# Attention stage: second-half weight combination of the sample steps moved from the Vector engine to GpSimd

A Trainium2 kernel in raw Bass, reviewed for correctness before it was run.

## The reference

~~~python
import math
import jax, jax.numpy as jnp
from jax import lax
import numpy as np
D_MODEL = 1024
BATCH = 1
SEQ = 256
DEPTH = 1
DEC_BATCH = 1
DEC_SEQ = 2048
PAST_LEN = 128
N_ATTN_HEADS = 4
QK_DIM = 64
V_DIM = 2 * QK_DIM
ATTN_WIDTH = N_ATTN_HEADS * V_DIM
QK_WIDTH = N_ATTN_HEADS * 2 * QK_DIM
N_FOURIER_GROUPS = 4
FOURIER_GROUP_DIM = 128
FOURIER_WIDTH = N_FOURIER_GROUPS * FOURIER_GROUP_DIM
MIX_WIDTH = ATTN_WIDTH + FOURIER_WIDTH
IN_WIDTH = 2 * QK_WIDTH + ATTN_WIDTH + FOURIER_WIDTH
D_FF = -(-8 * D_MODEL // (3 * 256)) * 256
ROPE_THETA = 10000.0
Q_BLOCK = 128
LN_EPS = 1e-5
ALPHA = (2 * DEPTH) ** 0.25
BETA = (8 * DEPTH) ** -0.25
N_MOD = 6
kernel_name = 'hymba_fnet_diffattn_deepnorm_encoder'
def _layer_norm(x):
    xf = x.astype(jnp.float32)
    mu = xf.mean(-1, keepdims=True)
    var = jnp.square(xf - mu).mean(-1, keepdims=True)
    return ((xf - mu) * lax.rsqrt(var + LN_EPS)).astype(x.dtype)
def _rms_norm(x):
    xf = x.astype(jnp.float32)
    return (xf * lax.rsqrt(jnp.mean(xf * xf, -1, keepdims=True) + LN_EPS)).astype(x.dtype)
def _rope_tables(seq):
    inv = ROPE_THETA ** (-jnp.arange(0, QK_DIM, 2, dtype=jnp.float32) / QK_DIM)
    ang = jnp.arange(seq, dtype=jnp.float32)[:, None] * inv[None, :]
    return jnp.cos(ang), jnp.sin(ang)
def _apply_rope(x, cos, sin):
    c = cos[None, :, None, None, :]
    s = sin[None, :, None, None, :]
    x1, x2 = jnp.split(x.astype(jnp.float32), 2, axis=-1)
    return jnp.concatenate([x1 * c - x2 * s, x2 * c + x1 * s], axis=-1).astype(x.dtype)
def _diff_attention(q, k, v, lam):
    b, s = q.shape[0], q.shape[1]
    nb = s // Q_BLOCK
    scale = QK_DIM ** -0.5
    qb = q.reshape(b, nb, Q_BLOCK, N_ATTN_HEADS, 2, QK_DIM).transpose(1, 0, 2, 3, 4, 5)
    def block(qi):
        sc = jnp.einsum('bqhcd,bkhcd->bhcqk', qi, k, preferred_element_type=jnp.float32) * scale
        p = jax.nn.softmax(sc, axis=-1)
        w = p[:, :, 0] - lam * p[:, :, 1]
        return jnp.einsum('bhqk,bkhd->bqhd', w.astype(v.dtype), v)
    o = lax.map(block, qb)
    return o.transpose(1, 0, 2, 3, 4).reshape(b, s, N_ATTN_HEADS, V_DIM)
def _fourier_mix(u, w_f):
    b, s, _ = u.shape
    ug = u.reshape(b, s, N_FOURIER_GROUPS, FOURIER_GROUP_DIM).astype(jnp.float32)
    f = jnp.fft.fft2(ug, axes=(1, 3), norm='ortho').real.astype(u.dtype)
    return jnp.einsum('bsgc,gcd->bsgd', f, w_f).reshape(b, s, FOURIER_WIDTH)
def _layer(x, c, l, w_ada, b_ada, w_in, lambda_q1, lambda_k1, lambda_q2, lambda_k2, subln_g,
           w_fourier, w_out, ln1_g, ln1_b, w_gate, w_up, w_down, ln2_g, ln2_b):
    b, s, _ = x.shape
    lambda_init = 0.8 - 0.6 * math.exp(-0.3 * l)
    mod = jnp.einsum('bd,de->be', jax.nn.silu(c), w_ada[l]) + b_ada[l]
    sh1, sc1, g1, sh2, sc2, g2 = jnp.split(mod[:, None, :], N_MOD, axis=-1)
    h = _layer_norm(x) * (1 + sc1) + sh1
    proj = jnp.einsum('bsd,de->bse', h, w_in[l])
    q, k, v, u = jnp.split(proj, [QK_WIDTH, 2 * QK_WIDTH, 2 * QK_WIDTH + ATTN_WIDTH], axis=-1)
    cos, sin = _rope_tables(s)
    q = _apply_rope(q.reshape(b, s, N_ATTN_HEADS, 2, QK_DIM), cos, sin)
    k = _apply_rope(k.reshape(b, s, N_ATTN_HEADS, 2, QK_DIM), cos, sin)
    v = v.reshape(b, s, N_ATTN_HEADS, V_DIM)
    lam = (jnp.exp(jnp.sum(lambda_q1[l].astype(jnp.float32) * lambda_k1[l].astype(jnp.float32)))
           - jnp.exp(jnp.sum(lambda_q2[l].astype(jnp.float32) * lambda_k2[l].astype(jnp.float32)))
           + lambda_init)
    o = _diff_attention(q, k, v, lam)
    o = _rms_norm(o) * subln_g[l] * (1 - lambda_init)
    f = _fourier_mix(u, w_fourier[l])
    mixed = jnp.concatenate([o.reshape(b, s, ATTN_WIDTH), f], axis=-1)
    mix_out = jnp.einsum('bse,ed->bsd', mixed, w_out[l])
    x = _layer_norm(ALPHA * x + (1 + g1) * mix_out) * ln1_g[l] + ln1_b[l]
    h = _layer_norm(x) * (1 + sc2) + sh2
    a = jax.nn.silu(jnp.einsum('bsd,df->bsf', h, w_gate[l])) * jnp.einsum('bsd,df->bsf', h, w_up[l])
    ffn = jnp.einsum('bsf,fd->bsd', a, w_down[l])
    x = _layer_norm(ALPHA * x + (1 + g2) * ffn) * ln2_g[l] + ln2_b[l]
    return x
def setup_inputs(seed: int = 0) -> dict:
    key = jax.random.key(seed)
    ks = jax.random.split(key, 24)
    nrm = lambda k, shape, s: jax.random.normal(k, shape, jnp.float32) * s
    w_in = nrm(ks[4], (DEPTH, D_MODEL, IN_WIDTH), D_MODEL ** -0.5)
    v_scale = jnp.concatenate([jnp.ones((2 * QK_WIDTH,), jnp.float32),
                               jnp.full((ATTN_WIDTH,), BETA, jnp.float32),
                               jnp.ones((FOURIER_WIDTH,), jnp.float32)])
    w_in = w_in * v_scale
    return {
        'x_prompt': nrm(ks[0], (BATCH, SEQ, D_MODEL), 1.0),
        'x_sample': nrm(ks[1], (DEC_BATCH, DEC_SEQ, D_MODEL), 1.0),
        'c_prompt': nrm(ks[2], (BATCH, D_MODEL), 1.0),
        'c_sample': nrm(ks[3], (DEC_BATCH, D_MODEL), 1.0),
        'w_ada': nrm(ks[5], (DEPTH, D_MODEL, N_MOD * D_MODEL), 0.1 * D_MODEL ** -0.5),
        'b_ada': nrm(ks[6], (DEPTH, N_MOD * D_MODEL), 0.01),
        'w_in': w_in,
        'lambda_q1': nrm(ks[7], (DEPTH, QK_DIM), 0.1),
        'lambda_k1': nrm(ks[8], (DEPTH, QK_DIM), 0.1),
        'lambda_q2': nrm(ks[9], (DEPTH, QK_DIM), 0.1),
        'lambda_k2': nrm(ks[10], (DEPTH, QK_DIM), 0.1),
        'subln_g': 1.0 + nrm(ks[11], (DEPTH, V_DIM), 0.02),
        'w_fourier': nrm(ks[12], (DEPTH, N_FOURIER_GROUPS, FOURIER_GROUP_DIM, FOURIER_GROUP_DIM), FOURIER_GROUP_DIM ** -0.5),
        'w_out': nrm(ks[13], (DEPTH, MIX_WIDTH, D_MODEL), BETA * MIX_WIDTH ** -0.5),
        'ln1_g': 1.0 + nrm(ks[14], (DEPTH, D_MODEL), 0.02),
        'ln1_b': nrm(ks[15], (DEPTH, D_MODEL), 0.02),
        'w_gate': nrm(ks[16], (DEPTH, D_MODEL, D_FF), BETA * D_MODEL ** -0.5),
        'w_up': nrm(ks[17], (DEPTH, D_MODEL, D_FF), BETA * D_MODEL ** -0.5),
        'w_down': nrm(ks[18], (DEPTH, D_FF, D_MODEL), BETA * D_FF ** -0.5),
        'ln2_g': 1.0 + nrm(ks[19], (DEPTH, D_MODEL), 0.02),
        'ln2_b': nrm(ks[20], (DEPTH, D_MODEL), 0.02),
    }
def reference(x_prompt, x_sample, c_prompt, c_sample, w_ada, b_ada, w_in, lambda_q1, lambda_k1,
              lambda_q2, lambda_k2, subln_g, w_fourier, w_out, ln1_g, ln1_b, w_gate, w_up, w_down,
              ln2_g, ln2_b):
    y_prompt = x_prompt
    y_sample = x_sample
    for l in range(DEPTH):
        y_prompt = _layer(y_prompt, c_prompt, l, w_ada, b_ada, w_in, lambda_q1, lambda_k1, lambda_q2,
                          lambda_k2, subln_g, w_fourier, w_out, ln1_g, ln1_b, w_gate, w_up, w_down,
                          ln2_g, ln2_b)
        y_sample = _layer(y_sample, c_sample, l, w_ada, b_ada, w_in, lambda_q1, lambda_k1, lambda_q2,
                          lambda_k2, subln_g, w_fourier, w_out, ln1_g, ln1_b, w_gate, w_up, w_down,
                          ln2_g, ln2_b)
    return (y_prompt, y_sample)
_drawn_inputs = setup_inputs
def setup_inputs(seed=0):
    import zlib
    import numpy as np
    out = dict(_drawn_inputs(seed))
    spreads = {}
    factors = {'lambda_q1': 31.712,
     'lambda_k1': 49.64,
     'lambda_q2': 24.467,
     'lambda_k2': 38.392,
     'subln_g': 61.69,
     'ln1_g': 23.651,
     'ln1_b': 23.459,
     'ln2_g': 23.545,
     'ln2_b': 24.214,
     'w_gate': 4.852,
     'w_up': 4.733,
     'w_down': 4.731}
    for name, (base, spread) in spreads.items():
        noise = np.random.default_rng([zlib.crc32(name.encode()), seed]).standard_normal(out[name].shape)
        drawn = base * np.exp(spread * noise) if base else spread * noise
        out[name] = __import__('jax').numpy.asarray(drawn.astype(out[name].dtype))
    for name, factor in factors.items():
        out[name] = (out[name] * factor).astype(out[name].dtype)
    return out
~~~

## The kernel before

This version passed the check below.

Parts that the change does not touch are left out, as marked.

~~~python
from contextlib import ExitStack
import math
import concourse.bass as bass
from concourse import mybir
F32 = mybir.dt.float32
F32R = mybir.dt.float32r
ALU = mybir.AluOpType
ACT = mybir.ActivationFunctionType
AX_X = mybir.AxisListType.X
P = 128
D = 1024
KD = D // P
PROMPT, SAMPLE = 256, 2048
PT, ST = PROMPT // P, SAMPLE // P
NT = PT + ST
HEADS, QK, MAPS = 4, 64, 2
GROUPS = 4
WIDTH = 2048
MOD = 6 * D
FF = 2816
FT = FF // P
EPS = 1e-5
F32_MAX = 3.4028234663852886e38
ALPHA = 2 ** 0.25
LAMBDA_INIT = 0.8 - 0.6
BLOCK_TILES = 6
SH1, SC1, G1, SH2, SC2, G2 = range(6)
class Scope:
# ... lines 29 to 32 left out
    def sb(self, name, shape, dt=F32):
        return self.ctx.enter_context(self.nc.sbuf_tensor(f"{self.tag}_{name}", shape, dt))
    def ps(self, name, shape, dt=F32):
        return self.ctx.enter_context(self.nc.psum_tensor(f"{self.tag}_{name}", shape, dt))
    def sem(self, name):
        self.sems.append(self.nc.alloc_semaphore(f"{self.tag}_{name}"))
# ... lines 39 to 65 left out
def w_in_piece(n):
    return n % KD, slice(n // KD * 512, (n // KD + 1) * 512)
LATER = (SH2 * D, SC2 * D, G1 * D, G2 * D)
def project(nc, keep, x, cT, w_ada, b_ada, lam_in, mod_rows, w_in, w_hi, rope, qs_d, ks_d, v_d, up_d, fold_d, b0_d, mid_d, q_landed, k_first, stored):
    with ExitStack() as ctx:
        s = Scope(nc, ctx, "proj")
        NCH = 4
# ... lines 73 to 98 left out
        RING = len(wa)
# ... lines 100 to 118 left out
        PIECES = 4 * KD
# ... lines 120 to 128 left out
        HALVES = 4 * len(LATER)
        SPLIT_AHEAD, NARROW = 18, 12
        ORDER = list(range(PT, NT)) + list(range(PT))
# ... lines 132 to 141 left out
        def _(sp):
            def load_ada(u):
# ... lines 144 to 147 left out
                part = LATER[u // 4] + u // 2 % 2 * 512
                rows = slice(u % 2 * (D // 2), (u % 2 + 1) * (D // 2))
                sp.dma_start(ada[:], w_ada[rows, part:part + 512].rearrange("(k p) c -> p k c", p=P)).then_inc(ada_landed, 16)
            def load_x(t):
# ... lines 152 to 156 left out
            def load_attention():
                sp.wait_ge(qk_stored, 64 * ST)
                sp.wait_ge(chunk_done[0], NT)
                for i in range(4):
                    for part in range(2):
                        at = 4 * (i // 2) + i % 2 * 2
                        keys = slice(PROMPT + i % 2 * D, PROMPT + (i % 2 + 1) * D)
                        sp.dma_start(w_hi[part * QK:(part + 1) * QK, at:at + 2, 0:512].bitcast(F32),
                                     ks_d[0, part, i // 2][:, keys].rearrange("c (q t) -> c q t", q=2)).then_inc(k_first[i], 16)
                sp.wait_ge(chunk_done[1], NT)
                load_queries(sp, w_hi, qs_d, 0, q_landed)
            def store_qk(t):
                sp.wait_ge(qklo_done, t + 1)
                cols = slice(ORDER[t] * P, (ORDER[t] + 1) * P)
                for n, dram in ((0, qs_d), (1, ks_d)):
                    for part, tile in ((0, qk_hi), (1, qk_lo)):
# ... lines 173 to 352 left out
        def _(pe):
# ... lines 354 to 362 left out
            def products(c, k, slot):
                cols = slice(c * 512, (c + 1) * 512)
                nc.tensor.matmul(acc[:, c, :], h_hi[:, slot, k, :], w_hi[:, k, cols], start=(k == 0), stop=False)
                nc.tensor.matmul(acc[:, c, :], h_hi[:, slot, k, :], w_lo[:, k, cols], start=False, stop=False)
# ... lines 367 to 436 left out
        def _(dve):
# ... lines 438 to 502 left out
            def take_sums(n):
                dve.wait_ge(sums_done, n + 1)
                at = slice(4 * (n % 2), 4 * (n % 2) + 4)
                out = (keep["mod"][:, (2 + n // 2) * KD:(3 + n // 2) * KD, :][:, at, :] if n < 4
                       else gate_cols[:, n // 2 - 2, :, at].rearrange("p r k -> p k r"))
# ... lines 508 to 589 left out
SAMPLE_STEPS = HEADS * ST
STEPS = SAMPLE_STEPS + PT
QUADS = SAMPLE_STEPS // 4 + PT
LAST_STEP = STEPS + 9
def is_prompt(N):
    return N >= SAMPLE_STEPS
def quad_of(N):
    return N // 4 if N < SAMPLE_STEPS else SAMPLE_STEPS // 4 + N - SAMPLE_STEPS
def last_of(m):
    return 4 * m + 3 if 4 * m < SAMPLE_STEPS else SAMPLE_STEPS + m - SAMPLE_STEPS // 4
def w_items(N):
    return 2 if is_prompt(N) else 4
def half_place(N, mp, h):
    return 2 * SAMPLE_STEPS * MAPS + (N - SAMPLE_STEPS) * MAPS + mp if is_prompt(N) else 2 * MAPS * N + 2 * mp + h
def summed_at(m):
    if m < SAMPLE_STEPS // 4:
        return range(4 * m + 6, 4 * m + 10)
    return range(SAMPLE_STEPS + 6 + m - SAMPLE_STEPS // 4, SAMPLE_STEPS + 7 + m - SAMPLE_STEPS // 4)
def turned_in(m):
    return summed_at(m)[-1] + 1
# ... lines 610 to 613 left out
def ring_order():
    place = {}
    for N in range(LAST_STEP):
        C = N - 2
# ... lines 618 to 629 left out
def load_queries(sp, w_hi, qs_d, m, landed):
    head, pair = divmod(m, ST // 2)
    cols = slice(PROMPT + pair * 2 * P, PROMPT + (pair + 1) * 2 * P)
    for form in range(2):
        for part in range(2):
            rows = slice((part ^ form) * QK, (part ^ form) * QK + QK)
            i = 4 * (m % 2) + 2 * form
            sp.dma_start(w_hi[rows, i:i + MAPS, 512:768].bitcast(F32),
                         qs_d[head, part].rearrange("m c t -> c m t")[:, :, cols]).then_inc(landed[m % 2], 16)
def attention(nc, keep, w_hi, q_landed, k_first, left, qs_d, ks_d, v_d, att_d, ahead, up_d, tab_p, w_f, chan):
    with ExitStack() as ctx:
        s = Scope(nc, ctx, "att")
        SC = QK ** -0.5
        HALF = ST // 2 * P
# ... lines 644 to 648 left out
        v_p = v_s[:, 0, 0:PT * HEADS, :].rearrange("p (t h) c -> p t h c", t=PT)
        e0 = s.sb("e0", [P, 3, ST * P])
        e1 = s.sb("e1", [P, 2, ST * P])
        w = s.sb("w", [P, 2, ST, 512])
        w_p = e1[:, :, HALF:].rearrange("p m (k q) -> p m k q", q=PROMPT)
        peak = s.sb("peak", [P, 2, MAPS, 8])
        sums = s.sb("sums", [P, 2, 2, MAPS])
        total = s.sb("total", [P, 2, MAPS, 4])
        ratio = s.sb("ratio", [P, 2, 8])
        coef = s.sb("coef", [P, 2, 4])
        scaled = s.sb("scaled", [P, 4])
# ... lines 660 to 671 left out
        f_hi, f_lo = w_hi[:, 0:2, 3 * 512:], w_hi[:, 2:4, 3 * 512:]
        sc = s.ps("sc", [P, 3, HALF])
        ring = s.ps("ring", [P, 4, P])
        o = s.ps("o", [P, 512])
# ... lines 676 to 679 left out
        s_done, peak_done, exp_done = s.sem("s_done"), s.sem("peak_done"), s.sem("exp_done")
        ratio_done, w_done, w2_done = s.sem("ratio_done"), s.sem("w_done"), s.sem("w2_done")
        ring_full, ring_read = s.sem("ring_full"), s.sem("ring_read")
        sum_done, osum_done, y2_done = s.sem("sum_done"), s.sem("osum_done"), s.sem("y2_done")
# ... lines 684 to 686 left out
        block = ctx.enter_context(nc.Block())
        def live(N):
            return 0 <= N < STEPS
        def halves_of(N):
            return 1 if is_prompt(N) else 2
        def projection_stored(eng):
            qk_stored, v_stored, up_stored, fold_stored, mid_stored, gates_stored = left
# ... lines 694 to 702 left out
        def _(sp):
# ... lines 704 to 718 left out
            def load_prompt():
                sp.wait_ge(s_done, half_place(ST * 3, 0, 0))
                for part in range(2):
                    for form in range(2):
                        rows = slice((part ^ form) * QK, (part ^ form) * QK + QK)
                        for mp in range(MAPS):
                            sp.dma_start(w_hi[rows, 4 * mp:4 * mp + HEADS, form * PROMPT:(form + 1) * PROMPT].bitcast(F32),
# ... lines 726 to 731 left out
            for part in range(2):
                rows = slice(part * QK, (part + 1) * QK)
                for mp in range(MAPS):
                    sp.dma_start(k_p[rows, mp].bitcast(F32), ks_d[:, part, mp].rearrange("h c t -> c h t")[:, :, 0:PROMPT]).then_inc(p_landed, 16)
            for N in range(LAST_STEP + 1):
                if N < SAMPLE_STEPS and N % 2 and N // 2 + 2 < SAMPLE_STEPS // 2:
                    load_q(N // 2 + 2)
                if N == ST - 1 or N == 2 * ST - 1:
# ... lines 740 to 753 left out
                for m in quads_with(lambda m: turned_in(m) + 3, N):
                    sp.wait_ge(*split_of(m))
                    for part, tile in ((0, f_hi), (1, f_lo)):
                        src = tile[:, m % 2, :].bitcast(F32)
                        if is_prompt(last_of(m)):
                            i = 2 * (last_of(m) - SAMPLE_STEPS)
                            sp.dma_start(att_d[part, i:i + 2].rearrange("h c t -> c h t")[:, :, 0:PROMPT],
                                         src.rearrange("p (h t) -> p h t", h=2)).then_inc(stored[m % 2], 16)
                        else:
                            head, quarter = divmod(m, ST // 4)
                            cols = slice(PROMPT + quarter * 512, PROMPT + (quarter + 1) * 512)
                            sp.dma_start(att_d[part, head][:, cols], src).then_inc(stored[m % 2], 16)
            for i in range(2):
# ... lines 767 to 769 left out
        def _(pe):
            def scores(N, mp, h):
                x = half_place(N, mp, h)
                if x >= 3:
                    pe.wait_ge(exp_done, x - 2)
                if is_prompt(N):
                    if N == SAMPLE_STEPS and mp == 0:
                        pe.wait_ge(p_landed, 16 * 12)
                    for i in range(2):
                        head = 2 * (N - SAMPLE_STEPS) + i
                        for t in range(PT):
                            tokens = slice(t * P, (t + 1) * P)
                            dst = sc[:, x % 3, (2 * i + t) * PROMPT:(2 * i + t + 1) * PROMPT]
                            nc.tensor.matmul(dst, q_p(0, mp, head)[:, tokens], k_p[:, mp, head, :], start=True, stop=False)
                            m = nc.tensor.matmul(dst, q_p(1, mp, head)[:, tokens], k_p[:, mp, head, :], start=False, stop=True)
                else:
                    if N == 0:
                        pe.wait_ge(k_first[2 * mp + h], 32)
                    if mp == 0 and h == 0:
                        if N % 2 == 0:
                            pe.wait_ge(q_landed[N // 2 % 2], 64 * (N // 4 + 1))
                        if N and N % ST == 0:
                            pe.wait_ge(k_landed[N // ST % 2], 64 * ((N // ST + 1) // 2))
                    tokens = slice(N % 2 * P, (N % 2 + 1) * P)
                    for c in range(2):
                        dst = sc[:, x % 3, c * 512:(c + 1) * 512]
# ... lines 796 to 805 left out
            def turn_weights(C, item):
                if item == 0:
                    pe.wait_ge(w_done, C + 1)
                if item == w_items(C) // 2:
                    pe.wait_ge(w2_done, C + 1)
                turn((C, item), [e0[:, C % 3, kt * P:(kt + 1) * P] for kt in range(4 * item, 4 * item + 4)])
            def sum_values(m, chunk):
                if chunk == 0:
                    N = last_of(m)
                    pe.wait_ge(ring_read, place[N, w_items(N) - 1] + 1)
                    if m:
                        pe.wait_ge(osum_done, m)
                    if is_prompt(N):
                        pe.wait_ge(vp_landed, 16)
                    elif m % (ST // 4) == 0:
                        head = m // (ST // 4)
                        pe.wait_ge(v_landed[head % 2], 16 * (head // 2 + 1))
                if is_prompt(last_of(m)):
                    i, t = divmod(chunk, PT)
                    head = 2 * (last_of(m) - SAMPLE_STEPS) + i
                    ins = nc.tensor.matmul(o[:, i * PROMPT:(i + 1) * PROMPT], v_p[:, t, head, :], w_p[:, m % 2, chunk, :],
                                           start=(t == 0), stop=(t == PT - 1))
# ... lines 828 to 834 left out
            for N in range(LAST_STEP):
                C = N - 2
                for g in range(4):
                    if live(N) and g % 2 < halves_of(N):
                        scores(N, g // 2, g % 2)
                    if live(C) and g < w_items(C):
                        turn_weights(C, g)
                    for m in range(QUADS):
# ... lines 843 to 851 left out
        def _(act):
            def take(key):
                act.wait_ge(ring_full, place[key] + 1)
            def store_weights(C, item):
                take((C, item))
                m = quad_of(C)
                if m >= 2 and not is_prompt(C) and C % 4 == 0 and item == 0:
                    act.wait_ge(sum_done, m - 1)
                if is_prompt(C):
                    dst = w_p[:, m % 2, 2 * item:2 * item + 2, :].rearrange("p k (t q) -> p t k q", t=PT)
                    src = ring[:].rearrange("p (t k) q -> p t k q", t=PT)
                else:
                    dst = w[:, m % 2, 4 * item:4 * item + 4, C % 4 * P:(C % 4 + 1) * P]
                    src = ring[:]
                nc.scalar.activation(dst, src, ACT.Copy).then_inc(ring_read, 1)
            def exponential(N, mp, h):
                x = half_place(N, mp, h)
                act.wait_ge(peak_done, 2 * N + mp + 1)
                if N >= 2 and mp and h == 0:
                    act.wait_ge(w2_done, N - 1)
                e = e1[:, N % 2] if mp else e0[:, N % 3]
                bias = peak[:, N % 2, mp, 4:8]
                if is_prompt(N):
                    act.wait_ge(bound_done, quad_of(N) - 1)
                    for i in range(4):
                        cols = slice(i * PROMPT, (i + 1) * PROMPT)
                        m = nc.scalar.activation(e[:, cols], sc[:, x % 3, cols], ACT.Exp, bias=bias[:, i:i + 1], scale=SC,
                                                 accum_out=total[:, quad_of(N) % 2, mp, i:i + 1])
                else:
                    m = nc.scalar.activation(e[:, h * HALF:(h + 1) * HALF], sc[:, x % 3, :], ACT.Exp, bias=bias[:, 0:1], scale=SC,
                                             accum_out=sums[:, N % 2, h, mp:mp + 1])
                m.then_inc(exp_done, 1)
            for N in range(LAST_STEP):
                C = N - 2
                for g in range(4):
                    for m in quads_with(turned_in, N) if g == 0 else ():
                        act.wait_ge(sum_done, m + 1)
                        if m >= 2:
                            act.wait_ge(ring_full, place["y", m - 2] + 1)
                        nc.scalar.activation(o_sum[:, m % 2, :], o[:], ACT.Copy).then_inc(osum_done, 1)
                    for m in quads_with(turned_in, N) if g == 1 else ():
                        take(("y", m))
                        if m >= 2:
                            act.wait_ge(zs_done, m - 1)
                        nc.scalar.activation(y[:, m % 2, :, :], ring[:], ACT.Copy, scale=keep["lam_scale"][:, 0:1]).then_inc(ring_read, 1)
                    for m in quads_with(lambda m: turned_in(m) + 2, N) if g == 3 else ():
                        take(("z", m))
                        if m >= 2:
                            act.wait_ge(*split_of(m - 2))
                        nc.scalar.activation(f_raw[:, m % 2, :], ring[:], ACT.Copy, scale=keep["subln_g"][:, 0:1]).then_inc(ring_read, 1)
                    E, mp, h = (N, 0, g - 2) if g >= 2 else (N - 1, 1, g)
                    if live(E) and h < halves_of(E):
                        exponential(E, mp, h)
                    if live(C) and g < w_items(C):
                        store_weights(C, g)
        @block.gpsimd
        def _(pool):
            pool.wait_ge(ready, 1)
            def bounds(m):
                pool.wait_ge(ratio_done, last_of(m) + 1)
                if m >= 4:
                    pool.wait_ge(var_done, m - 3)
                pool.drain()
                nc.gpsimd.tensor_tensor(scaled[:], total[:, m % 2, 0, :], keep["lam_scale"][:].to_broadcast([P, 4]), ALU.mult)
                pool.drain()
                both = scaled[:].unsqueeze(1).to_broadcast([P, 2, 4])
                nc.gpsimd.tensor_tensor(bound_t[:], both, coef[:], ALU.mult)
                pool.drain()
                nc.gpsimd.tensor_tensor(bound[:, m % 4], bound_t[:], both, ALU.mult).then_inc(bound_done, 1)
            def squares(m):
                pool.wait_ge(ring_read, place["y", m] + 1)
                if m:
                    pool.wait_ge(var_done, m)
                nc.gpsimd.tensor_tensor(y2[:], y[:, m % 2], y[:, m % 2], ALU.mult).then_inc(y2_done, 1)
            def rescale(m):
                slot = m % 2
                pool.wait_ge(var_done, m + 1)
                nc.gpsimd.tensor_tensor(rstd[:, slot], var[:, slot], halves[:], ALU.pow)
                pool.drain()
                nc.gpsimd.tensor_tensor(rstd[:, slot], rstd[:, slot], flag[:, slot], ALU.mult)
                pool.drain()
                if m >= 2:
                    pool.wait_ge(ring_full, place["z", m - 2] + 1)
                nc.gpsimd.tensor_tensor(z[:, slot], y[:, slot], rstd[:, slot].unsqueeze(2).to_broadcast([P, 4, P]),
                                        ALU.mult).then_inc(zs_done, 1)
            def split_out(m):
                pool.wait_ge(ring_read, place["z", m] + 1)
                if m >= 2:
                    pool.wait_ge(stored[m % 2], 32 * (m // 2))
                nc.gpsimd.tensor_copy(f_hi[:, m % 2, :], f_raw[:, m % 2, :])
                pool.drain()
                nc.gpsimd.tensor_tensor(f_lo[:, m % 2, :], f_raw[:, m % 2, :], f_hi[:, m % 2, :].bitcast(F32),
                                        ALU.subtract).then_inc(flo_done, 1)
            for N in range(LAST_STEP + 1):
                for m in quads_with(lambda m: turned_in(m) + 1, N):
                    rescale(m)
                for m in quads_with(lambda m: turned_in(m) + 3, N):
                    if not is_late(m):
                        split_out(m)
                for m in quads_with(lambda m: last_of(m) + 1, N):
                    bounds(m)
                for m in quads_with(turned_in, N):
                    if not is_late(m):
                        squares(m)
        @block.vector
        def _(dve):
            projection_stored(dve)
            nc.vector.memset(halves[:], -0.5)
            nc.vector.memset(coef[:, 0, :], EPS)
            nc.vector.memset(coef[:, 1, :], F32_MAX).then_inc(ready, 1)
            def highest(N, mp, h):
                x = half_place(N, mp, h)
                dve.wait_ge(s_done, x + 1)
                if is_prompt(N):
                    nc.vector.reduce_max(peak[:, N % 2, mp, 0:4], sc[:, x % 3, :].rearrange("p (i k) -> p i k", k=PROMPT), AX_X)
                else:
                    nc.vector.reduce_max(peak[:, N % 2, mp, h:h + 1], sc[:, x % 3, :], AX_X)
            def negate(N, mp):
                dve.drain()
                at_n = peak[:, N % 2, mp]
                if is_prompt(N):
                    nc.vector.tensor_scalar(at_n[:, 4:8], at_n[:, 0:4], -SC, None, ALU.mult).then_inc(peak_done, 1)
                else:
                    nc.vector.tensor_scalar(at_n[:, 4:5], at_n[:, 0:1], at_n[:, 1:2], -SC, ALU.max, ALU.mult).then_inc(peak_done, 1)
            def ratios(B):
                slot, m = B % 2, quad_of(B)
                dve.wait_ge(exp_done, half_place(B, 1, halves_of(B) - 1) + 1)
                if is_prompt(B):
                    nc.vector.reciprocal(ratio[:, slot, 4:8], total[:, m % 2, 1, :])
                    dve.drain()
                    nc.vector.scalar_tensor_tensor(ratio[:, slot, 0:4], ratio[:, slot, 4:8], keep["neg_lam"][:, 0:1],
                                                   total[:, m % 2, 0, :], ALU.mult, ALU.mult).then_inc(ratio_done, 1)
                else:
                    if B % 4 == 0 and m >= 2:
                        dve.wait_ge(bound_done, m - 1)
                    at_b = total[:, m % 2, :, B % 4]
                    nc.vector.tensor_tensor(at_b, sums[:, slot, 0, :], sums[:, slot, 1, :], ALU.add)
                    dve.drain()
                    nc.vector.reciprocal(ratio[:, slot, 4:5], at_b[:, 1:2])
                    dve.drain()
                    nc.vector.tensor_scalar(ratio[:, slot, 0:1], ratio[:, slot, 4:5], at_b[:, 0:1],
                                            keep["neg_lam"][:, 0:1], ALU.mult, ALU.mult).then_inc(ratio_done, 1)
                dve.drain()
            def weigh(B, half):
                if is_prompt(B):
                    parts = [(slice(i * PROMPT, (i + 1) * PROMPT), i) for i in (2 * half, 2 * half + 1)]
                else:
                    parts = [(slice(half * HALF, (half + 1) * HALF), 0)]
                for cols, i in parts:
                    m = nc.vector.scalar_tensor_tensor(e0[:, B % 3, cols], e1[:, B % 2, cols], ratio[:, B % 2, i:i + 1],
                                                       e0[:, B % 3, cols], ALU.mult, ALU.add)
                m.then_inc((w_done, w2_done)[half], 1)
            def variance(m):
                slot = m % 2
                if is_late(m):
                    dve.wait_ge(ring_read, place["y", m] + 1)
                    nc.vector.tensor_tensor(y2[:], y[:, slot], y[:, slot], ALU.mult)
                    dve.drain()
                else:
                    dve.wait_ge(y2_done, m + 1)
                dve.wait_ge(bound_done, m + 1)
                if m >= 2:
                    dve.wait_ge(zs_done, m - 1)
                nc.vector.tensor_reduce(square[:, slot], y2[:], AX_X, ALU.add)
                dve.drain()
                nc.vector.tensor_tensor(flag[:, slot], square[:, slot], bound[:, m % 4, 1, :], ALU.is_le)
                nc.vector.scalar_tensor_tensor(var[:, slot], square[:, slot], 1.0 / P, bound[:, m % 4, 0, :], ALU.mult, ALU.add)
                dve.drain()
                nc.vector.tensor_scalar(var[:, slot], var[:, slot], 1e-30, None, ALU.max).then_inc(var_done, 1)
            def split_out(m):
                dve.wait_ge(ring_read, place["z", m] + 1)
                dve.wait_ge(stored[m % 2], 32 * (m // 2))
                nc.vector.tensor_copy(f_hi[:, m % 2, :], f_raw[:, m % 2, :])
                dve.drain()
                nc.vector.tensor_tensor(f_lo[:, m % 2, :], f_raw[:, m % 2, :], f_hi[:, m % 2, :].bitcast(F32),
                                        ALU.subtract).then_inc(flo_late, 1)
            for N in range(LAST_STEP + 1):
                if live(N):
                    highest(N, 0, 0)
                if live(N - 2):
                    weigh(N - 2, 1)
                if live(N):
                    if not is_prompt(N):
                        highest(N, 0, 1)
                    negate(N, 0)
                if live(N - 1):
                    ratios(N - 1)
                if live(N):
                    highest(N, 1, 0)
                if live(N - 1):
                    weigh(N - 1, 0)
                if live(N):
                    if not is_prompt(N):
                        highest(N, 1, 1)
                    negate(N, 1)
                for m in quads_with(turned_in, N):
                    variance(m)
                for m in quads_with(lambda m: turned_in(m) + 3, N):
                    if is_late(m):
                        split_out(m)
FFN_ORDER = list(range(PT, NT)) + list(range(PT))
OPERANDS = 7
H_B11, H_T2, H_T3, H_B21, H_T4, H_T1, H_B22 = range(OPERANDS)
CHUNKS = PT + 4 * 4
PROMPT_SET = -1
def chunk_place(i):
    return (PROMPT_SET, i) if i < PT else divmod(i - PT, 4)
def last_chunk(part):
    return PT - 1 if part == PROMPT_SET else PT + 4 * part + 3
def first_bank(part):
    return 0 if part % 2 else 4
def fourier_to_end(nc, keep, ahead, x, fold_d, b0_d, mid_d, up_d, tab_p, tab_s, signs, att_d, w_out, mod_rows, ln1_g, ln1_b, x1_d, h7_d,
                   total_d, w_gu, w_dn, ln2_g, ln2_b, y):
    with ExitStack() as ctx:
        s = Scope(nc, ctx, "tail")
        W = GROUPS * P
        rounded = s.sb("rounded", [P, 35840], F32R)
        plain = s.sb("plain", [P, 17408])
        def cut(at, dims, names, **sizes):
            n = math.prod(sizes.values()) * dims
            return rounded[:, at:at + n].rearrange(f"p ({names} z) -> p {names} z", **sizes)
        def cut_plain(at, dims, names, **sizes):
            n = math.prod(sizes.values()) * dims
            return plain[:, at:at + n].rearrange(f"p ({names} z) -> p {names} z", **sizes)
        op_hi, op_lo = cut(0, W, "i", i=3), cut(1536, W, "i", i=3)
# ... lines 1077 to 1130 left out
        BLOCKS, TILES, PARTS = NT // BLOCK_TILES, BLOCK_TILES, FT // 2
        PAIRS = TILES // 2
        HALF = PAIRS * P
        BANKS = 2 * TILES
        CHUNKS7 = OPERANDS * PAIRS
        RINGS = (6, 8, 8)
        DOWN_ORDER = (0, 2, 1, 3, 4, 5)
        A_ORDER = ((0, 0), (1, 0), (1, 1), (0, 1))
        w_hi, w_lo = cut(0, 512, "j", j=OPERANDS), cut(3584, 512, "j", j=OPERANDS)
        dn_hi, dn_lo = cut(7168, D, "i", i=2), cut(9216, D, "i", i=2)
        h_hi, h_lo = ([cut(first if j == 0 else rest + (j - 1) * 4 * HALF, HALF, "k", k=4) for j in range(OPERANDS)]
                      for first, rest in ((32768, 11264), (34304, 20480)))
        a_hi, a_lo = cut(29696, HALF, "i c", i=2, c=2), cut(31232, HALF, "i c", i=2, c=2)
        spare = cut_plain(7168, 512, "i", i=2)
        norm_g, norm_b = plain[:, 0:D], plain[:, D:2 * D]
        raw = cut_plain(2048, 512, "i h", i=2, h=2)
        io = cut_plain(4096, D, "i", i=2)
        both, less = plain[:, 6144:6656], plain[:, 6656:7168]
        up, sil = cut_plain(7168, HALF, "i c", i=2, c=2), cut_plain(8704, HALF, "i c", i=2, c=2)
        total = cut_plain(10240, D, "j", j=TILES)
        gate2 = x1_n
# ... lines 1152 to 1202 left out
        LAST = NT - TILES
# ... lines 1204 to 1224 left out
        def _(sp):
# ... lines 1226 to 1330 left out
            def finish(n):
                j = DOWN_ORDER[n]
                for half in range(2):
                    cols = slice(half * 512, (half + 1) * 512)
                    sp.wait_ge(y_done, LAST + 2 * n + half + 1)
                    sp.dma_start(y[FFN_ORDER[LAST + j]][:, cols], total[:, j, cols]).then_inc(y_stored, 16)
# ... lines 1337 to 1400 left out
            def step(b, part, G):
                F = 2 * G
# ... lines 1403 to 1413 left out
                down_weights(part, G)
                if not is_last(b, part):
                    weights(F + 2)
                if G == 1:
                    store_sums(NT - 2)
                    rows_of_the_norm()
                if closes(part) and not is_last(b, part):
                    for c in range(CHUNKS7):
                        hidden(b + 1, c // PAIRS, c % PAIRS)
# ... lines 1423 to 1442 left out
        def _(act):
# ... lines 1444 to 1531 left out
            def copy_first(F, dst):
                act.wait_ge(prod_done, OPERANDS * F + 1)
                nc.scalar.activation(dst, gu[:, 0, 0:HALF], ACT.Copy).then_inc(x_done, 1)
            def first_of_gate(G):
                if G:
# ... lines 1537 to 1602 left out
            def step(b, part, G):
                F = 2 * G
                refills = closes(part) and not is_last(b, part)
                if part:
                    first_of_gate(G)
# ... lines 1608 to 1636 left out
                for j in range(OPERANDS):
# ... lines 1638 to 1644 left out
                    if G == 0 and j == 3:
                        normalise1(NT - 1)
                    if not is_last(b, part):
                        split_w(F + 2, j)
                    if j in (3, 4):
# ... lines 1650 to 1672 left out
        def _(pool):
# ... lines 1674 to 1711 left out
            def split_h(b, j):
                for q in range(2):
                    r = chunk_of(b, j, q)
                    pool.wait_ge(hhi_done, r + 1)
                    src = h_in(b, PAIRS * j + q).rearrange("p (k t) -> p k t", t=P)
                    cols = slice(q * P, (q + 1) * P)
                    nc.gpsimd.tensor_tensor(h_lo[j][:, :, cols], src, h_hi[j][:, :, cols].bitcast(F32), ALU.subtract).then_inc(hlo_pool, 1)
            def split_a(G, n):
# ... lines 1720 to 1727 left out
            def gate_sums(G, n):
# ... lines 1729 to 1731 left out
                for half in range(2) if n >= TILES - PT else (None,):
                    cols = slice(0, D) if half is None else slice(half * 512, (half + 1) * 512)
                    tile = total[:, DOWN_ORDER[n], cols]
                    ins = nc.gpsimd.tensor_tensor(tile, tile, gate2[:] if half is None else last_gate(n, half), ALU.mult)
# ... lines 1736 to 1768 left out
            def step(b, part, G):
                F = 2 * G
                refills = closes(part) and not is_last(b, part)
                if norms_late(b, part - 1):
                    shift(io[:, 1, :]).then_inc(y_done, 1)
# ... lines 1774 to 1820 left out
        def _(pe):
            def sums(i):
# ... lines 1823 to 1835 left out
                for g in range(GROUPS):
                    if part == 0 and k == 0 and g >= 2:
                        pe.wait_ge((midlo_done, mid_out)[g - 2], 1)
                    rows = slice(g * P, (g + 1) * P)
                    dst = bank[:, base + g, :]
                    stop = k == (PT - 1 if part == PROMPT_SET else 3)
# ... lines 1842 to 1851 left out
            def channels(dst, tr, g, hi, lo, start, stop):
                rows = slice(g * P, (g + 1) * P)
                nc.tensor.matmul(dst, chan_hi[:, tr, rows], hi, start=start, stop=False)
                nc.tensor.matmul(dst, chan_hi[:, tr, rows], lo, start=False, stop=False)
                return nc.tensor.matmul(dst, chan_lo[:, tr, rows], hi, start=False, stop=stop)
            def mix_channels(part):
                for g in range(GROUPS):
                    pe.wait_ge(slo_done, GROUPS * (part + 1) + g + 1)
                    if part == PROMPT_SET:
                        for tr in range(2):
                            cols = slice(tr * PROMPT, (tr + 1) * PROMPT)
                            m = channels(bank[:, first_bank(part) + g, 0:PROMPT], tr, g, sum_hi[:, g, cols], sum_lo[:, g, cols],
                                         tr == 0, tr == 1)
# ... lines 1865 to 1878 left out
            def products(t, half):
# ... lines 1880 to 1888 left out
                for k in range(4 * half, 4 * half + 4):
                    if t == 0:
                        pe.wait_ge(wo_lo_done, k + 1)
                    for c in range(2):
                        cols = slice(c * 512, (c + 1) * 512)
                        dst = acc[:, slot, c, :]
                        nc.tensor.matmul(dst, m_hi[:, slot, k, :], wo_hi[:, k, cols], start=(k == 0), stop=False)
# ... lines 1896 to 1931 left out
            def phase(b, part, F):
                for j in range(OPERANDS):
# ... lines 1934 to 1948 left out
                    elif F:
                        pe.wait_ge(bank_read[bank], F if bank in (0, 3) else 2 * F)
                    dst = gu[:, bank, 0:HALF]
                    for k in range(4):
                        cols = slice(k * P, (k + 1) * P)
                        nc.tensor.matmul(dst, w_hi[:, j, cols], h_hi[j][:, k, :], start=(k == 0), stop=False)
                        nc.tensor.matmul(dst, w_hi[:, j, cols], h_lo[j][:, k, :], start=False, stop=False)
                        m = nc.tensor.matmul(dst, w_lo[:, j, cols], h_hi[j][:, k, :], start=False, stop=(k == 3))
                    m.then_inc(prod_done, 1)
            def down(G):
                pe.wait_ge(dnlo_done, 2 * G + 2)
                for m_ in range(BANKS):
# ... lines 1961 to 1972 left out
                    dst = dn(m_)
                    tokens = slice(q * P, (q + 1) * P)
                    for i in range(2):
                        cols = slice(half * 512, (half + 1) * 512)
                        nc.tensor.matmul(dst, a_hi[:, i, c, tokens], dn_hi[:, i, cols], start=(i == 0), stop=False)
                        nc.tensor.matmul(dst, a_hi[:, i, c, tokens], dn_lo[:, i, cols], start=False, stop=False)
# ... lines 1979 to 1991 left out
        def _(dve):
# ... lines 1993 to 2087 left out
            def split_h(b, j):
                r = chunk_of(b, j, 2)
                dve.wait_ge(hhi_done, r + 1)
                src = h_in(b, PAIRS * j + 2).rearrange("p (k t) -> p k t", t=P)
                cols = slice(2 * P, 3 * P)
                nc.vector.tensor_tensor(h_lo[j][:, :, cols], src, h_hi[j][:, :, cols].bitcast(F32), ALU.subtract).then_inc(hlo_dve, 1)
            def split_down(G, i):
                dve.wait_ge(dnhi_done, 2 * G + i + 1)
                nc.vector.tensor_tensor(dn_lo[:, i, :], dn_raw[:, i, :], dn_hi[:, i, :].bitcast(F32), ALU.subtract).then_inc(dnlo_done, 1)
            def take(F, j, first, dst):
                dve.wait_ge(prod_done, OPERANDS * F + j + 1)
                return nc.vector.tensor_tensor(dst, first, gu[:, j % 4, 0:HALF], ALU.add)
            def take_u(F, c):
                dve.wait_ge(x_done, F + 1)
# ... lines 2102 to 2140 left out
            def gate_last(n):
                G = PARTS * BLOCKS - 1
# ... lines 2143 to 2230 left out
            def step(b, part, G):
                F = 2 * G
                opens = part == 0
                refills = closes(part) and not is_last(b, part)
                def beside_gate(m):
                    if G == 1 and m == 6:
# ... lines 2237 to 2261 left out
                if G == 1:
                    split_down(0, 0)
                if not opens:
                    split_down(G - 1, 1)
                take_c11(F, sil)
# ... lines 2267 to 2320 left out
def layer(nc, a):
    def scratch(name, shape, dt=F32):
        return nc.dram_tensor(name, shape, dt, kind="Internal").ap()
# ... lines 2324 to 2389 left out
def kernel(**inputs):
# ... lines 2391 to 2409 left out
    args = {k: nc.dram_tensor(f"in_{k}", v.shape, F32, kind="ExternalInput").ap() for k, v in arrays.items()}
    y = nc.dram_tensor("y", (NT, P, D), F32, kind="ExternalOutput").ap()
# ... lines 2412 to 2419 left out
~~~

## The change

The differential weights `e0 + ratio * e1` were formed on the Vector engine in two halves per step. For the 64 sample steps the late half now runs on GpSimd as a `tensor_scalar` followed by a `tensor_tensor`, while the Vector engine keeps the early half and both halves of the two prompt steps. `w2_done` still counts one finished late half per step, so the PE and ScalarE waits keep their values. New Vector waits protect `ratio` from being rewritten early and mark the hand-over of the semaphore at the first prompt step.

~~~diff
--- before.py
+++ after.py
@@ -906,8 +906,14 @@
                         store_weights(C, g)
         @block.gpsimd
         def _(pool):
             pool.wait_ge(ready, 1)
+            def weigh(B):
+                late = slice(HALF, 2 * HALF)
+                pool.wait_ge(ratio_done, B + 1)
+                nc.gpsimd.tensor_scalar(e1[:, B % 2, late], e1[:, B % 2, late], ratio[:, B % 2, 0:1], 0.0, ALU.mult, ALU.add)
+                pool.drain()
+                nc.gpsimd.tensor_tensor(e0[:, B % 3, late], e0[:, B % 3, late], e1[:, B % 2, late], ALU.add).then_inc(w2_done, 1)
             def bounds(m):
                 pool.wait_ge(ratio_done, last_of(m) + 1)
                 if m >= 4:
                     pool.wait_ge(var_done, m - 3)
@@ -952,8 +958,10 @@
                     bounds(m)
                 for m in quads_with(turned_in, N):
                     if not is_late(m):
                         squares(m)
+                if live(N - 1) and not is_prompt(N - 1):
+                    weigh(N - 1)
         @block.vector
         def _(dve):
             projection_stored(dve)
             nc.vector.memset(halves[:], -0.5)
@@ -975,8 +983,10 @@
                     nc.vector.tensor_scalar(at_n[:, 4:5], at_n[:, 0:1], at_n[:, 1:2], -SC, ALU.max, ALU.mult).then_inc(peak_done, 1)
             def ratios(B):
                 slot, m = B % 2, quad_of(B)
                 dve.wait_ge(exp_done, half_place(B, 1, halves_of(B) - 1) + 1)
+                if B >= 2:
+                    dve.wait_ge(w2_done, B - 1)
                 if is_prompt(B):
                     nc.vector.reciprocal(ratio[:, slot, 4:8], total[:, m % 2, 1, :])
                     dve.drain()
                     nc.vector.scalar_tensor_tensor(ratio[:, slot, 0:4], ratio[:, slot, 4:8], keep["neg_lam"][:, 0:1],
@@ -999,8 +1009,10 @@
                     parts = [(slice(half * HALF, (half + 1) * HALF), 0)]
                 for cols, i in parts:
                     m = nc.vector.scalar_tensor_tensor(e0[:, B % 3, cols], e1[:, B % 2, cols], ratio[:, B % 2, i:i + 1],
                                                        e0[:, B % 3, cols], ALU.mult, ALU.add)
+                if half and B == SAMPLE_STEPS:
+                    dve.wait_ge(w2_done, B)
                 m.then_inc((w_done, w2_done)[half], 1)
             def variance(m):
                 slot = m % 2
                 if is_late(m):
@@ -1027,9 +1039,9 @@
                                         ALU.subtract).then_inc(flo_late, 1)
             for N in range(LAST_STEP + 1):
                 if live(N):
                     highest(N, 0, 0)
-                if live(N - 2):
+                if live(N - 2) and is_prompt(N - 2):
                     weigh(N - 2, 1)
                 if live(N):
                     if not is_prompt(N):
                         highest(N, 0, 1)
~~~

## The check

The check is the build for the chip, then a run in the instruction-level simulator with its race detector on. The run must end, and the outputs must be finite and agree with the reference within bounds. The ways it can end:

A. it passes
B. a data race: two accesses to the same memory (SBUF, PSUM or DRAM) that nothing orders, a PSUM bank conflict among them
C. a semaphore race: a wait that different increments can meet, or an increment or clear that is not ordered with a wait and can change what the wait sees
D. deadlock or hang: instructions wait on each other for ever, whether the build finds the cycle, the simulator stops, or the run times out
E. NaN or inf turns up in an output or on the way
F. wrong values: finite, but they differ from the reference by more than the check allows
G. a read of memory that was never written or still holds another tile's data, or an access out of bounds
H. the build refuses the kernel: no space, an operand or instruction that the hardware rules do not allow, or a check of the builder such as low-precision accumulation
I. the chip stops the program with an error

## The review, before the run

Numbers: `SAMPLE_STEPS` = 64, `STEPS` = 66, `HALF` = 1024. `w2_done` receives 64 increments from GpSimd (B = 0..63) and two from Vector (B = 64, 65). The total of 66 matches the largest wait, `C + 1` = 66.

**Sample steps, checked**
- Inputs of the GpSimd `weigh(B)`: `pool.wait_ge(ratio_done, B + 1)` follows `ratios(B)`, which waits for the last exponential of B. Safe.
- The in-place `e1` product is followed by `pool.drain()` before the add reads it. Safe.
- Early half of `e1`: Vector's `weigh(B, 0)` may now finish after `w2_done` rises. `exponential(B+2, 1, 0)` also waits for `peak_done` from `negate(B+2, 1)`, which is later in Vector order and behind a drain. Safe.
- Late half of `e1`: ScalarE waits `w2_done >= N - 1`, so `weigh(N-2)` is finished. Safe for sample steps.
- `e0`: PE items 2 and 3 read columns from 1024 up and wait `w2_done >= C + 1`. ScalarE rewrites the slot three steps later, after taking all four ring items of B. Safe.
- `ratio`: `ratios(B)` waits `w2_done >= B - 1`, so the GpSimd read of the same slot two steps earlier is over. Safe while only GpSimd counts.
- `w_p` aliases the late half of `e1`. Slot 0 is written for step 64 after `ratios(64)` saw 63, so `weigh(62)` is done. Slot 1 depends on the count 64, discussed below.
- Deadlock: pool trip N needs `ratio_done` N from Vector trip N. Vector trip N needs only pool trip N-2 for `w2_done`. `squares` precedes `weigh`, so `variance` is not held behind it. PE trip N needs `weigh(N-2)` from pool trip N-1. No cycle found.
- Legality: all GpSimd operands are fp32 SBUF. The Trainium skill's GPSIMD page bars that engine from PSUM, and none is touched here.
- Numerics: a multiply, an add of 0.0 and an add, all fp32. Harmless.

**Hand-over at step 64, least trusted**

The guard is `if half and B == SAMPLE_STEPS: dve.wait_ge(w2_done, B)`. It stands after the loop that emits both `scalar_tensor_tensor` instructions. The following `m.then_inc(...)` attaches the increment to the second of them, which was already emitted before the wait. The stream is therefore: op, op that increments `w2_done`, wait for 64. The wait cannot hold that increment back, and the increment can even help to satisfy the wait.

Another edge might still order GpSimd's 64th increment, from `weigh(63)`, before Vector's first.
- `ratios(64)` waits only for 63, which is `weigh(62)`.
- `exponential(64, 1, 0)` also waits only for 63.
- `bound_done` 16 comes from `bounds(15)`, which precedes `weigh(63)` in pool trip 64.
- PE issues `scores(65, 1, 0)` at g = 2 before `turn_weights(63, 2)`, so the `s_done` that Vector sees in trip 65 does not pass through PE's wait for 64.
- In Vector trip 66 `highest` is not live, so `weigh(64, 1)` comes with no further wait.
- `split_out(13)`, if it runs on Vector in trip 65, waits for ring and store events older than weights of step 63.

No edge is left. After 63, the value 64 can come from GpSimd's `weigh(63)` or from Vector's `weigh(64, 1)`. Three real consumers wait for 64: PE before transposing late `e0` of step 63, ScalarE in `exponential(65, 1, 0)`, and `ratios(65)` before rewriting `ratio[:, 1]`. Each may pass while GpSimd is still working on step 63. Likely timing hides this, because Vector is about two trips later, but the order is not enforced. A race detector should object to the semaphore itself; a data race on `e0` or `ratio` is the secondary symptom.

Placing the wait before the loop, or giving the prompt steps their own semaphore, would close it.

Chances: A 13%, B 10%, C 69%, D 3%, E 0.5%, F 1%, G 0.5%, H 2.5%, I 0.5%.

Forecast: C

## The result

The version failed with a semaphore race.

~~~text
SemaphoreRace: DVE (I-11223) increments semaphore 124:att_w2_done from 64 to 65 and is not ordered after PE (I-7659)'s wait for it >= 64, which can be met by Pool (I-9649) (incremented it to 64) and also by this update: on hardware the wait may pass after either.
~~~

## The repair

A later version passed the same check. Against the failing version:

~~~diff
--- before.py
+++ after.py
@@ -997,27 +997,27 @@
                     at_b = total[:, m % 2, :, B % 4]
                     nc.vector.tensor_tensor(at_b, sums[:, slot, 0, :], sums[:, slot, 1, :], ALU.add)
                     dve.drain()
                     nc.vector.reciprocal(ratio[:, slot, 4:5], at_b[:, 1:2])
                     dve.drain()
                     nc.vector.tensor_scalar(ratio[:, slot, 0:1], ratio[:, slot, 4:5], at_b[:, 0:1],
                                             keep["neg_lam"][:, 0:1], ALU.mult, ALU.mult).then_inc(ratio_done, 1)
                 dve.drain()
             def weigh(B, half):
+                if half and B == SAMPLE_STEPS:
+                    dve.wait_ge(ring_full, place[B - 1, 2] + 1)
                 if is_prompt(B):
                     parts = [(slice(i * PROMPT, (i + 1) * PROMPT), i) for i in (2 * half, 2 * half + 1)]
                 else:
                     parts = [(slice(half * HALF, (half + 1) * HALF), 0)]
                 for cols, i in parts:
                     m = nc.vector.scalar_tensor_tensor(e0[:, B % 3, cols], e1[:, B % 2, cols], ratio[:, B % 2, i:i + 1],
                                                        e0[:, B % 3, cols], ALU.mult, ALU.add)
-                if half and B == SAMPLE_STEPS:
-                    dve.wait_ge(w2_done, B)
                 m.then_inc((w_done, w2_done)[half], 1)
             def variance(m):
                 slot = m % 2
                 if is_late(m):
                     dve.wait_ge(ring_read, place["y", m] + 1)
                     nc.vector.tensor_tensor(y2[:], y[:, slot], y[:, slot], ALU.mult)
                     dve.drain()
                 else:
                     dve.wait_ge(y2_done, m + 1)
~~~

## Which parts matter

Each of these was run through the same check:

- only the part of the repair at lines 1006 to 1006 (from `if is_prompt(B):`) of the failing version: passed the check
- only the part of the repair at lines 1013 to 1014 (from `if half and B == SAMPLE_STEPS:`) of the failing version: failed with a semaphore race, as before

## Why

**Fault.** Before the change the Vector engine was the only engine that incremented `w2_done`. It works in order, so a count of 64 could only mean that step 63 was finished. The change gives the semaphore two incrementers. GpSimd's `weigh(B)` supplies 64 increments, for B = 0 to 63. Vector's `weigh(B, 1)` supplies two, for B = 64 and 65.

The guard meant for the hand-over is `if half and B == SAMPLE_STEPS:` with `dve.wait_ge(w2_done, B)`. It stands after the loop that emits the `scalar_tensor_tensor` instructions. `m.then_inc(...)` then attaches the increment to the last of those, which is already ahead of the wait in Vector's stream. The wait holds back only what follows it.

**How the message arises.** An increment from 64 to 65 by DVE must be Vector's first, from `weigh(64, 1)` in Vector trip 66. Pool's increment to 64 is `weigh(63)` in Pool trip 64. PE waits for 64 once: in trip 65, `turn_weights(63, 2)` issues `pe.wait_ge(w2_done, C + 1)` with C = 63.

Nothing in the printed code puts Vector's increment after that PE wait, or even after Pool's `weigh(63)`:
- `ratios(64)` waits only for 63.
- In PE trip 65, `scores(65, 1, 0)` comes before `turn_weights(63, 2)` at g = 2, so `s_done` carries no order.
- In Vector trip 66, `weigh(64, 1)` precedes `ratios(65)`.

With Pool at 63, Vector's increment could therefore bring the count to 64. In the simulated run Pool came first, as "from 64 to 65" shows. The checker objects to the missing order.

**Repair.** The inserted lines make Vector wait on `ring_full` for `place[B - 1, 2] + 1` before emitting the instructions of step 64's late half. That is item 2 of step 63, exactly the PE turn that sits behind the wait for 64. Vector's first increment now follows PE's wait, and only Pool can have met it. The other two waits for 64 are covered too:
- ScalarE's wait in `exponential(65, 1, 0)` is in its trip 66, after `store_weights(63, 2)` in trip 65 has taken the same ring item.
- `ratios(65)` follows the new wait in Vector's own stream.

This is a cure: the order really exists, and the one wait removed is repeated by `ratios(65)`, which comes next in Vector's stream.

**Parts.** The insertion alone passed. Removing the old wait alone failed as before. The removal is tidying; the misplaced wait is useless but harmless once the new one stands.

**Not settled.** Moving the old `w2_done` wait in front of the loop was not run. It would order Vector after Pool's 64th increment, but not after PE's wait, which is what the message asks for. Whether the checker would accept it is unknown. The runs also do not separate the old guard's place from what it waited on; the code alone shows that the place was wrong.

## On a chip

Harm is possible: if GpSimd fell far enough behind, PE could pass its wait on Vector's increment and transpose the late columns of `e0` for step 63 before GpSimd's add had landed, giving wrong weights without an error. This rests on the code and on the Trainium skill's "Trainium Architecture — The Big Picture", which says that the engines run in parallel and synchronise only through semaphores. No run shows it happening; in the simulated order Pool's increment came first.

## The review in hindsight

The forecast was right. The step that decided it was reading where the increment is attached: "The stream is therefore: op, op that increments `w2_done`, wait for 64." The search for any other edge between `weigh(63)` and `weigh(64, 1)` then found none, and PE was named first among the waiters.

One claim went beyond the evidence, the suggested cure: "Placing the wait before the loop, or giving the prompt steps their own semaphore, would close it." Neither was run. The first puts Vector behind Pool's increment, so by the code a count of 64 would again mean that step 63 is finished, but it leaves Vector's own increment unordered with PE's wait, which is the order the message names. Whether it would satisfy the check is not shown.

A smaller point: ScalarE was rightly listed as a consumer at risk, but its wait in trip 66 stands behind `store_weights(63, 2)` in trip 65, so it goes wrong only if PE's wait does. That is part of why one wait on the ring item was enough here.

## What to carry to other kernels

When part of a counting semaphore's work moves to another engine, find the value at which the incrementing engine changes, and list every wait for that value. At each of those waits, check that the new engine's first increment cannot stand in for the old engine's last one; waiting on something that a waiter produces afterwards, as this repair does with `ring_full`, gives that order for that waiter. Check also where a guard lands in the instruction stream: an increment belongs to the instruction it is attached to, and a wait emitted after that instruction cannot delay it.
